# A change to a kernel

A Trainium2 kernel in Tile. Each change is traced through the code before it is run; then its result is given, and at the end why.

## The inputs

From the reference program:

~~~python
D_MODEL = 1024
BATCH = 1
SEQ = 512
DEPTH = 1
HEAD_DIM = 64
N_HEADS = D_MODEL // HEAD_DIM
DIL_HEADS = N_HEADS // 2
SB_HEADS = N_HEADS - DIL_HEADS
DIL_WIDTH = DIL_HEADS * HEAD_DIM
SB_WIDTH = SB_HEADS * HEAD_DIM
QKV_WIDTH = 3 * DIL_WIDTH + 3 * SB_WIDTH
DILATED_BRANCHES = ((128, 1), (512, 4), (2048, 16))
ROPE_DIM = HEAD_DIM // 4
ROPE_THETA = 500000.0
Q_BLOCK = 128
PEER_HEADS = 8
N_SUBKEYS = 128
N_EXPERTS = N_SUBKEYS * N_SUBKEYS
PEER_KEY_DIM = 256
PEER_TOPK = 16
TOKEN_BLOCK = 128
LN_EPS = 1e-5
DEEPNORM_ALPHA = (2.0 * DEPTH) ** 0.25
DEEPNORM_BETA = (8.0 * DEPTH) ** -0.25
kernel_name = "hybrid_dilated_stickbreak_peer_deepnorm"
_drawn_inputs = setup_inputs
def setup_inputs(seed: int = 0) -> dict:
    key = jax.random.key(seed)
    ks = jax.random.split(key, 12)
    f32 = jnp.float32
    x = jax.random.normal(ks[0], (BATCH, SEQ, D_MODEL), f32)
    col_scale = jnp.concatenate([
        jnp.ones((2 * DIL_WIDTH,), f32), jnp.full((DIL_WIDTH,), DEEPNORM_BETA, f32),
        jnp.ones((2 * SB_WIDTH,), f32), jnp.full((SB_WIDTH,), DEEPNORM_BETA, f32)])
    w_in = jax.random.normal(ks[1], (DEPTH, D_MODEL, QKV_WIDTH), f32) * (D_MODEL ** -0.5) * col_scale
    w_out = jax.random.normal(ks[2], (DEPTH, D_MODEL, D_MODEL), f32) * (D_MODEL ** -0.5) * DEEPNORM_BETA
    ln1_g = 1.0 + 0.02 * jax.random.normal(ks[3], (DEPTH, D_MODEL), f32)
    ln1_b = 0.02 * jax.random.normal(ks[4], (DEPTH, D_MODEL), f32)
    peer_wq = jax.random.normal(ks[5], (DEPTH, D_MODEL, PEER_HEADS * PEER_KEY_DIM), f32) * (D_MODEL ** -0.5)
    peer_sub_keys = jax.random.normal(ks[6], (DEPTH, PEER_HEADS, 2, N_SUBKEYS, PEER_KEY_DIM // 2), f32) \
        * ((PEER_KEY_DIM // 2) ** -0.5)
    peer_u = jax.random.normal(ks[7], (DEPTH, N_EXPERTS, D_MODEL), f32) * (D_MODEL ** -0.5)
    peer_v = jax.random.normal(ks[8], (DEPTH, N_EXPERTS, D_MODEL), f32) * DEEPNORM_BETA * (PEER_HEADS ** -0.5)
    ln2_g = 1.0 + 0.02 * jax.random.normal(ks[9], (DEPTH, D_MODEL), f32)
    ln2_b = 0.02 * jax.random.normal(ks[10], (DEPTH, D_MODEL), f32)
    return {"x": x, "w_in": w_in, "w_out": w_out, "ln1_g": ln1_g, "ln1_b": ln1_b,
            "peer_wq": peer_wq, "peer_sub_keys": peer_sub_keys, "peer_u": peer_u,
            "peer_v": peer_v, "ln2_g": ln2_g, "ln2_b": ln2_b}
def setup_inputs(seed=0):
    import zlib
    import numpy as np
    out = dict(_drawn_inputs(seed))
    spreads = {}
    factors = {}
    for name, (base, spread) in spreads.items():
        noise = np.random.default_rng([zlib.crc32(name.encode()), seed]).standard_normal(out[name].shape)
        drawn = base * np.exp(spread * noise) if base else spread * noise
        out[name] = __import__('jax').numpy.asarray(drawn.astype(out[name].dtype))
    for name, factor in factors.items():
        out[name] = (out[name] * factor).astype(out[name].dtype)
    return out
~~~

## The kernel

This version passes the check below. Parts that the changes do not touch are left out, as marked.

~~~python
from contextlib import ExitStack
from itertools import cycle
import numpy as np
import concourse.bass as bass
import concourse.tile as tile
from concourse import mybir
from concourse._compat import with_exitstack
F32 = mybir.dt.float32
F32R = mybir.dt.float32r
BF16 = mybir.dt.bfloat16
I32 = mybir.dt.int32
U32 = mybir.dt.uint32
AF = mybir.ActivationFunctionType
OP = mybir.AluOpType
AX = mybir.AxisListType
PSUM = bass.MemoryType.PSUM
P = 128
S = 512
D = 1024
KD = D // P
NT = S // P
HD = 64
NH = 8
PH = 8
TOPK = 16
NSEL = PH * TOPK
ALPHA = float(np.float32(2.0 ** 0.25))
EPS = 1e-5
NEG = -1.0e30
FMIN = -3.0e38
CUTS = [16, 8, 5, 4, 3, 2, 2, 2] + [1] * 8
OFFS = [sum(CUTS[:i]) for i in range(16)]
NCAND = sum(CUTS)
def make_consts():
# ... lines 35 to 43 left out
    for delta in range(NT - 1, -1, -1):
        d = delta * P + t - s
        mult = ((d >= 0) & (d <= 128)).astype(np.float64) + ((d >= 0) & (d % 4 == 0)) + ((d >= 0) & (d % 16 == 0))
        with np.errstate(divide="ignore"):
            blocks.append(np.where(mult > 0, -np.log(mult), -NEG))
    mask_a = np.concatenate(blocks, axis=1).astype(np.float32)
    mask_b = np.where(t < s, 0.0, NEG).astype(np.float32)
# ... lines 51 to 58 left out
    w[r, r] = 2 * i
    w[32 + r, r] = w[64 + r, r] = -1
    w[96] = -(i * i // P * P)
    w[97] = 1 - i * i % P
    w = w.reshape(P, 32 * P).astype(mybir.dt.np(BF16))
    return {"c_w": w, "c_cs": cs, "c_maska": mask_a, "c_maskb": mask_b, "c_tri": tri, "c_small": small,
            "c_ident": np.eye(P, dtype=np.float32)}
PARTS = (0,), (1, 2, 3)
SPAN = slice(0, P), slice(P, S)
ND = S - 2 * P
GRP = 16
NG32 = ND // GRP
CG = 8
TG = 4
LEAD = 36
KT = 6
MIXB = (6, 4, 4)
PRE0 = 72
QGATH = 3
QH = 2
PRE1 = 7
GSTEP = 24
GBUF = 3
GB1, GB2, GB3 = 5, 4, 2
NG = 4 * P
GEND = P - 12
PLAIN = (98, 102, 106, 110, 114)
VX = P - LEAD + 2
WBUF = 4
GST = 64
MAGIC = 12582912.0
PRE = 2 * P - 8
@with_exitstack
def build(ctx, nc, tc, a):
    def open_pool(stack, name, side, bufs=1, space=None):
        kw = {"space": space} if space is not None else {}
        return stack.enter_context(tc.tile_pool(name=name, bufs=bufs, side=side, **kw))
    const = open_pool(ctx, "const", "left")
    keep = open_pool(ctx, "keep", "left")
    ps_h = open_pool(ctx, "ps_h", "left", 2, PSUM)
    front = ctx.enter_context(ExitStack())
    ps_f = open_pool(front, "ps_f", "right", 1, PSUM)
    gat = open_pool(ctx, "gat", "right")
    rqs = ExitStack()
    rp = open_pool(rqs, "rp", "right")
    xsp = open_pool(rqs, "xsp", "right")
    wsp = open_pool(rqs, "wsp", "right")
    rq = open_pool(rqs, "rq", "right")
    g3 = open_pool(rqs, "g3", "right")
    wst = open_pool(ctx, "wst", "left", 2)
    qs = ExitStack()
    qkv = open_pool(qs, "qkv", "left")
# ... lines 111 to 113 left out
    def high(pool, src, shape, nm, bufs=2):
        hi = pool.tile(shape, F32R, name=nm + "h", bufs=bufs)
        lo = pool.tile(shape, F32R, name=nm + "l", bufs=bufs)
        nc.scalar.activation(hi, src, AF.Copy)
        return hi, lo
    def low(src, parts):
        nc.vector.tensor_sub(parts[1], src, parts[0].bitcast(F32))
    def mm3(ps, ah, al, bh, bl, first, last, **kw):
        nc.tensor.matmul(ps, ah, bh, start=first, stop=False, **kw)
        nc.tensor.matmul(ps, ah, bl, start=False, stop=False, **kw)
        nc.tensor.matmul(ps, al, bh, start=False, stop=last, **kw)
    def wload(src, shape):
        w = wst.tile(shape, F32, name="w", bufs=WBUF)
        nc.sync.dma_start(w, src)
        parts = high(wsp, w, shape, "w")
        low(w, parts)
        return parts
    mm_banks = cycle(("m0", "m1", "m2"))
    def bank(nm):
        if nm == "mm":
            nm = next(mm_banks)
        return (ps_h if nm == "h" else ps_f).tile([P, 512], F32, name=nm, bufs=2 if nm == "h" else 1)
    def half_stats(r, st, i):
        nc.vector.bn_stats(st[:, i], r[:, i * 512:(i + 1) * 512])
    def stats_tile():
        return keep.tile([P, 2, 6], F32, name="st", bufs=4)
    def stats(st):
        s_ = stats_steps(st)
        next(s_)
        return next(s_)
    def stats_steps(st):
        mv = keep.tile([P, 2], F32, name="mv", bufs=2)
        nc.vector.bn_aggr(mv, st.rearrange("p a b -> p (a b)"))
        w = keep.tile([P, 4], F32, name="lw", bufs=2)
        nc.vector.tensor_scalar_add(w[:, 0:1], mv[:, 1:2], EPS)
        nc.scalar.activation(w[:, 1:2], w[:, 0:1], AF.Ln)
        nc.scalar.activation(w[:, 2:3], w[:, 1:2], AF.Exp, scale=-0.5)
        yield mv
        nc.vector.tensor_mul(w[:, 3:4], w[:, 2:3], w[:, 2:3])
        nc.vector.tensor_mul(w[:, 3:4], w[:, 3:4], w[:, 0:1])
        nc.vector.tensor_scalar(w[:, 3:4], w[:, 3:4], -0.5, 1.5, op0=OP.mult, op1=OP.add)
        nc.vector.tensor_mul(w[:, 2:3], w[:, 2:3], w[:, 3:4])
        yield mv, w[:, 2:3]
    def transpose4(src, nm="tr"):
        tr = bank(nm).rearrange("p (j t) -> p j t", j=4)
        for j in range(4):
            nc.tensor.transpose(tr[:, j], src[:, j * P:(j + 1) * P], ident)
        return tr
    nc.scalar.preload_act_table_set("natural_log_exp_and_others")
    ones = const.tile([P, 1], F32, name="ones")
    nc.vector.memset(ones, 1.0)
    x2 = keep.tile([P, NT, D], F32, name="x2")
    gate0 = keep.tile([P, NSEL], F32, name="gate0")
    eidx = [[keep.tile([P, NSEL // 2], I32, name=f"eidx{t}{e}") for e in range(2)] for t in range(2)]
    hg = keep.tile([P, NSEL], F32, name="hg")
    gate1 = keep.tile([P, NSEL], F32, name="gate1")
    hg1 = keep.tile([P, NSEL], F32, name="hg1")
    gd = tc.dram_tile([P, P // CG - 1, NG32 - 1, CG, GRP], F32, name="gd")
    xh = xsp.tile([P, KD, S - P], F32R, name="x2h")
    xl = xsp.tile([P, KD, S - P], F32R, name="x2l")
    x0f = xsp.tile([P, KD, P], F32, name="x0f")
    o0f = xsp.tile([P, KD, P], F32, name="o0f")
    kA = qkv.tile([P, 4, S], F32, name="kA")
    kB = qkv.tile([P, 4, S], F32, name="kB")
    qA, qB = {}, {}
    v = qkv.tile([P, NT, D], F32, name="v")
    ident = const.tile([P, P], F32, name="c_ident")
    cs = qw.tile([P, NT, 32], F32, name="c_cs")
    small = const.tile([P, 48 + P], F32, name="c_small")
    iota = small[:, 48:]
    smallb = const.tile([P, 48], BF16, name="smallb")
    def xs(tb, k):
        sl = slice((tb - 1) * P, tb * P)
        return xh[:, k, sl], xl[:, k, sl]
    def split_x(k, t):
        nc.scalar.activation(xh[:, k], t, AF.Copy)
        nc.vector.tensor_sub(xl[:, k], t, xh[:, k].bitcast(F32))
    def rotary(q, tb):
        c_ = cs[:, tb, None, :]
        t1 = qw.tile([P, NH, 16], F32, name="t1")
        t2 = qw.tile([P, NH, 16], F32, name="t2")
        nc.vector.tensor_mul(t1, q[:, :, 0:16], c_[:, :, 0:16].to_broadcast([P, NH, 16]))
        nc.vector.tensor_mul(t2[:, :, 0:8], q[:, :, 8:16], c_[:, :, 16:24].to_broadcast([P, NH, 8]))
        nc.vector.tensor_mul(t2[:, :, 8:16], q[:, :, 0:8], c_[:, :, 24:32].to_broadcast([P, NH, 8]))
        nc.vector.tensor_add(q[:, :, 0:16], t1, t2)
    def turn(q, dst):
        tr = bank("tr").rearrange("p (j t) -> p j t", j=4)
        for j in range(4):
            nc.tensor.transpose(tr[:, j], q[:, 2 * j:2 * j + 2].rearrange("p h d -> p (h d)"), ident)
        nc.scalar.activation(dst, tr, AF.Copy)
    GROUPS = ("rot", kA, 1.0), ("tok", 0, 1.0), ("rot", qA, -0.125), ("t", kB, 1.0), ("t", qB, 0.125), ("tok", 512, 1.0)
    def target(g, pair):
        dst = GROUPS[g][1]
        if isinstance(dst, dict):
            dst[pair] = qkv.tile([P, 4, len(PARTS[pair]) * P], F32, name=f"q{'AB'[dst is qB]}{pair}")
            return dst[pair]
        return dst if isinstance(dst, int) else dst[:, :, SPAN[pair]]
    def scaled(tb, kind, scale, ps):
        q = qw.tile([P, NH, HD], F32, name="q", bufs=2)
        nc.scalar.activation(q.rearrange("p h d -> p (h d)"), ps, AF.Copy, scale=scale)
        if kind == "rot":
            rotary(q, tb)
        return q
    def place_tok(tb, kind, dst, scale, ps):
        if kind == "tok":
            nc.scalar.activation(v[:, tb, dst:dst + 512], ps, AF.Copy)
            return
        turn(scaled(tb, kind, scale, ps), dst)
    def project_block0():
        late = {}
        n = 0
        for g, (kind, _, scale) in enumerate(GROUPS):
            dst = target(g, 0)
            ps = bank("mm")
            wd, kn = (256, 4) if kind == "t" else (512, 2)
            for i in range(4):
                ch, kq = (i // 2, i % 2) if kind == "t" else (0, i)
                w = wst.tile([P, kn, wd], F32, name="w", bufs=WBUF)
                src = a["w_in"][g, i].rearrange("p (k c) -> p k c", k=kn)
                if g == i == 0:
                    for k in range(2):
                        (nc.scalar, nc.sync)[k].dma_start(w[:, k], src[:, k])
                        (nc.sync, nc.scalar)[k].dma_start(x0f[:, 2 * k:2 * k + 2], a["x0T"][:, 2 * k:2 * k + 2])
                    nc.sync.dma_start(x0f[:, 4:], a["x0T"][:, 4:])
                else:
                    nc.sync.dma_start(w, src)
                for k in range(kn):
                    kk = kn * kq + k
                    nc.tensor.matmul(ps[:, ch * wd:(ch + 1) * wd], x0f[:, kk], w[:, k], start=kk == 0, stop=kk == KD - 1)
                n += 1
                if n in late:
                    turn(*late.pop(n))
                yield
            if g == 0:
                for t, n_ in ((ident, "c_ident"), (cs, "c_cs"), (small, "c_small")):
                    nc.gpsimd.dma_start(t, a[n_])
            if kind == "tok":
                place_tok(0, kind, dst, scale, ps)
            else:
                late[n + (2 if kind == "rot" else 1)] = scaled(0, kind, scale, ps), dst
    def project_in():
        tbs = PARTS[1]
        n = len(tbs)
        split = {}
        def ahead(m):
            if m < 4 * len(GROUPS):
                kn, wd = (4, 256) if GROUPS[m // 4][0] == "t" else (2, 512)
                split[m] = wload(a["w_in"][m // 4, m % 4].rearrange("p (k c) -> p k c", k=kn), [P, kn, wd])
        for g, (kind, _, scale) in enumerate(GROUPS):
            dst = target(g, 1)
            pst = None if kind == "t" else [bank("mm") for _ in range(n)]
            wd, kn = (256, 4) if kind == "t" else (512, 2)
            for i in range(4):
                ch, kq = (i // 2, i % 2) if kind == "t" else (0, i)
                if g == 0:
                    for k in range(2):
                        t = qw.tile([P, 3 * P], F32, name="xt", bufs=2)
                        nc.sync.dma_start(t, a["xT"][:, 2 * kq + k, P:])
                        split_x(2 * kq + k, t)
                if g == i == 0:
                    ahead(0)
                    yield
                ahead(4 * g + i + 1)
                wh, wl = split.pop(4 * g + i)
                if kind == "t" and kq == 0:
                    pst = [bank("mm") for _ in range(2)]
                for k in range(kn):
                    kk = kn * kq + k
                    if kind == "t":
                        for j in range(2):
                            sl = slice(j * P, (j + 1) * P)
                            mm3(pst[j][:, :n * P], wh[:, k, sl], wl[:, k, sl], xh[:, kk], xl[:, kk], kk == 0, kk == KD - 1)
                    else:
                        for t in range(n):
                            mm3(pst[t], *xs(tbs[t], kk), wh[:, k], wl[:, k], kk == 0, kk == KD - 1)
                    if k < kn - 1:
                        yield
                if kind == "t" and kq == 1:
                    for j in range(2):
                        nc.scalar.activation(dst[:, 2 * ch + j], pst[j][:, :n * P], AF.Copy, scale=scale)
                yield
            if kind != "t":
                for t in range(n):
                    place_tok(tbs[t], kind, dst if kind == "tok" else dst[:, :, t * P:(t + 1) * P], scale, pst[t])
    def group(tb):
        st = {"po": bank("h")}
        for n_ in ("nm", "z", "rz"):
            st[n_] = work.tile([P, NH], F32, name=n_, bufs=3)
        return st
    def head_a(tb, h, st, tag):
# ... lines 304 to 308 left out
        s_ = work.tile([P, 512], F32, name="su", bufs=5)
        nc.vector.tensor_tensor_reduce(s_[:, :n], ps[:, :n], maska[:, (3 - tb) * P:], 1.0, 3.0e38,
                                       op0=OP.add, op1=OP.min, accum_out=st["nm"][:, h:h + 1])
        yield
        nc.scalar.activation(s_[:, :n], s_[:, :n], AF.Exp, bias=st["nm"][:, h:h + 1], scale=-1.0, accum_out=st["z"][:, h:h + 1])
        yield
        tr = ps.rearrange("p (b t) -> p b t", b=4)
        for kb in range(tb + 1):
            nc.tensor.transpose(tr[:, kb], s_[:, kb * P:(kb + 1) * P], ident)
        yield
        pT = s_.rearrange("p (b t) -> p b t", b=4)
        nc.scalar.activation(pT[:, :tb + 1], tr[:, :tb + 1], AF.Copy)
        yield
        for kb in range(tb + 1):
            nc.tensor.matmul(st["po"][:, h * HD:(h + 1) * HD], pT[:, kb], v[:, kb, h * HD:(h + 1) * HD], start=kb == 0, stop=kb == tb)
        yield
    def head_b(tb, h, st, tag):
# ... lines 326 to 334 left out
        u = work.tile([P, 512], F32, name="su", bufs=5)
# ... lines 336 to 338 left out
        yield
        nc.vector.scalar_tensor_tensor(u[:, :n], zf, 0.0, u[:, :n], op0=OP.max, op1=OP.add)
        yield
        nc.tensor.matmul(zf, tri, u[:, :n], start=False, stop=tb == 0, skip_group_check=True)
# ... lines 343 to 347 left out
        at = u.rearrange("p (b t) -> p b t", b=4)
# ... lines 349 to 351 left out
    def close_a(st):
        o = work.tile([P, 512], F32, name="o", bufs=3)
        nc.vector.reciprocal(st["rz"], st["z"])
        nc.vector.tensor_mul(o.rearrange("p (h d) -> p h d", h=NH), st["po"].rearrange("p (h d) -> p h d", h=NH), st["rz"][:, :, None].to_broadcast([P, NH, HD]))
        return o
    def close_b(st):
        o = work.tile([P, 512], F32, name="o", bufs=3)
        nc.scalar.activation(o, st["po"], AF.Copy)
        return o
    def heads(tb, done, one, close, k0):
        st = group(tb)
        for h in range(NH):
            for _ in one(tb, h, st, next(tags)):
                pass
            yield
        done.append((close(st), tb, k0))
    def heads_a(tb, done):
        return heads(tb, done, head_a, close_a, 0)
    def heads_b(tb, done):
        return heads(tb, done, head_b, close_b, 4)
    def xcol(tb, ks):
        return x1[:, ks] if tb == 1 else xf[:, ks, (tb - 2) * P:(tb - 1) * P]
    def place(done):
        for o, tb, k0 in done:
            tr = transpose4(o)
            if tb:
                nc.scalar.activation(xcol(tb, slice(k0, k0 + 4)), tr, AF.Copy)
                continue
            nc.scalar.activation(o0f[:, k0:k0 + 4], tr, AF.Copy)
        done.clear()
    def epilogue(kind, tb, st):
        o = (close_a if kind == "a" else close_b)(st)
        yield
        place([(o, tb, 0 if kind == "a" else 4)])
        yield
    def four_a(g, st, tag):
# ... lines 388 to 393 left out
        u, w = (work.tile([P, 512], F32, name="su", bufs=5).rearrange("p (i t) -> p i t", i=4) for _ in range(2))
        nc.vector.tensor_add(u, ps, maska[:, None, 3 * P:].to_broadcast([P, 4, P]))
        nc.vector.tensor_reduce(st["nm"][:, hs], u, axis=AX.X, op=OP.min)
        nc.vector.tensor_sub(u, u, st["nm"][:, hs, None].to_broadcast([P, 4, P]))
        nc.scalar.activation(u, u, AF.Exp, scale=-1.0)
# ... lines 399 to 409 left out
    def four_b(g, st, tag):
# ... lines 411 to 418 left out
        u = work.tile([P, 512], F32, name="su", bufs=5)
        nc.scalar.activation(u, zf, AF.Abs)
        nc.scalar.activation(u, u, AF.Exp, scale=-1.0)
        nc.scalar.activation(u, u, AF.Ln, bias=ones)
        nc.vector.scalar_tensor_tensor(u, zf, 0.0, u, op0=OP.max, op1=OP.add)
        yield
        nc.tensor.matmul(zf, tri, u, start=False, stop=True, skip_group_check=True)
# ... lines 426 to 431 left out
    def x0(ks):
        return x0f[:, ks]
    def until(main, side, ratio):
        n = 0
        for _ in main:
            n += 1
            while n >= ratio:
                n -= ratio
                next(side, None)
    def chain(*steps):
        for s_ in steps:
            yield from s_
    def run(*steps):
        ratio = steps[-1] if isinstance(steps[-1], tuple) else (1,) * len(steps)
        for _ in mix(*steps[:len(ratio)], ratio):
            pass
    def mix(*steps):
        ratio = steps[-1]
        live = [(s_, r) for s_, r in zip(steps, ratio)]
        while live:
            for s_, r in list(live):
                for _ in range(r):
                    if next(s_, s_) is s_:
                        live.remove((s_, r))
                        break
                    yield
    def head(steps, n):
        for _ in range(n):
            if next(steps, steps) is steps:
                return
            yield
    sts = {}
    top, topi = {}, {}
    def add_out(tb, c, ps):
        sl = slice(c * 512, (c + 1) * 512)
        nc.vector.scalar_tensor_tensor(x2[:, tb, sl], x2[:, tb, sl], ALPHA, ps, op0=OP.mult, op1=OP.add)
        if c == 0:
            sts[tb] = stats_tile()
        half_stats(x2[:, tb], sts[tb], c)
    def wraw(src, shape):
        w = wst.tile(shape, F32, name="w", bufs=WBUF)
        nc.sync.dma_start(w, src)
        return w
    def first_out(kq):
        for c in range(2):
            if c not in psf:
                psf[c] = bank(("h", "mm")[c])
            w = wraw(a["w_out"][c, kq], [P, 2, 512])
            for k in range(2):
                kk = 2 * kq + k
                nc.tensor.matmul(psf[c], o0f[:, kk], w[:, k], start=kk == 0, stop=kk == KD - 1)
            if kq == 3:
                add_out(0, c, psf[c])
            yield
    psf = {}
    wo, ln1 = {}, []
    def load_out():
        for c in range(2):
            for kq in range(4):
                wo[c, kq] = wop.tile([P, 2, 512], F32, name=f"wo{c}{kq}")
                nc.scalar.dma_start(wo[c, kq], a["w_out"][c, kq])
                yield
        for n in ("ln1_g", "ln1_b"):
            ln1.append(wop.tile([P, D], F32, name=n))
            nc.scalar.dma_start(ln1[-1], a[n].to_broadcast([P, D]))
            yield
    def project_out(tb):
        for c in range(2):
            ps = bank(("m2", "tr")[c])
            for kq in range(4):
                for k in range(2):
                    kk = 2 * kq + k
                    nc.tensor.matmul(ps, xcol(tb, kk), wo[c, kq][:, k], start=kk == 0, stop=kk == KD - 1)
                yield
            if c == 0:
                yield
            add_out(tb, c, ps)
    def normalize(tb):
        t = [] if tb == 0 else ln1
        if tb == 0:
            for n in ("ln1_g", "ln1_b"):
                t.append(wst.tile([P, D], F32, name="w", bufs=WBUF))
                nc.sync.dma_start(t[-1], a[n].to_broadcast([P, D]))
        r = x2[:, tb]
        s_ = stats_steps(sts[tb])
        mv = next(s_)
        halves = [slice(g * 512, (g + 1) * 512) for g in range(2)]
        for sl in halves:
            nc.vector.scalar_tensor_tensor(r[:, sl], r[:, sl], mv[:, 0:1], t[0][:, sl], op0=OP.subtract, op1=OP.mult)
        if tb:
            yield
        mv, rs = next(s_)
        for sl in halves:
            nc.vector.scalar_tensor_tensor(r[:, sl], r[:, sl], rs, t[1][:, sl], op0=OP.mult, op1=OP.add)
        yield
        if tb > 1:
            yield
        for g in range(2):
            tr = transpose4(r[:, g * 512:(g + 1) * 512], ("tr", "m2" if tb else "a")[g])
            ks = slice(4 * g, 4 * g + 4)
            if tb:
                nc.scalar.activation(xcol(tb, ks), tr, AF.Copy)
            else:
                nc.scalar.activation(x0(ks), tr, AF.Copy)
        yield
    def topk16(tb, i, sc):
        for _ in topk_ops(tb, i, sc):
            pass
    def topk_ops(tb, i, sc):
        s2 = rq.tile([P, P], F32, name="s2", bufs=3)
        nc.vector.max(top[tb][:, i, 0:8], sc)
        yield
        nc.vector.max_index(topi[tb][:, i, 0:8], top[tb][:, i, 0:8], sc)
        yield
        nc.vector.match_replace(s2, top[tb][:, i, 0:8], sc, FMIN)
        yield
        nc.vector.max(top[tb][:, i, 8:16], s2)
        yield
        nc.vector.max_index(topi[tb][:, i, 8:16], top[tb][:, i, 8:16], s2)
        yield
    def keys(c):
        skT = rq.tile([P, 2, P], F32, name="skT", bufs=2)
        nc.sync.dma_start(skT, a["skT"][:, 2 * c:2 * c + 2])
        return skT
    def tops(tbs):
        for tb in tbs:
            p = r1 if tb == 1 else rp
            top[tb] = p.tile([P, 16, 16], F32, name=f"top{tb}")
            topi[tb] = p.tile([P, 16, 16], U32, name=f"topi{tb}")
    def query_first():
        tops((0,))
        ws = [wraw(a["peer_wq"][:, 0, kh], [P, 4, 256]) for kh in range(2)]
        for c in range(8):
            skT = keys(c)
            sc = rq.tile([P, 3, P], F32, name="sc", bufs=2)
            for j in range(2):
# ... lines 568 to 571 left out
                qT = rq.tile([P, 3 * P], F32, name="qT", bufs=2)[:, :P]
# ... lines 573 to 582 left out
    def load_q(c):
        if c < 8:
            for kh in range(2):
                wqt[c, kh] = wq.tile([P, 4, 256], F32, name="wq", bufs=4)
                nc.sync.dma_start(wqt[c, kh], a["peer_wq"][:, c, kh])
            skt[c] = keys(c)
    def q_mm(it, tbs):
        c, j = it // 2, it % 2
        fresh = it not in qps
        if fresh:
            qps[it] = bank("ab"[j])[:, :3 * P]
        for kk in range(KD):
            w = wqt[c, kk // 4][:, kk % 4, j * P:(j + 1) * P]
            rows = [(slice(P, 3 * P), xf[:, kk])] if 2 in tbs else []
            if 1 in tbs:
                rows.append((slice(0, P), x1[:, kk]))
            for n, (sl, x_) in enumerate(rows):
                nc.tensor.matmul(qps[it][:, sl], w, x_, start=fresh and kk == n == 0, stop=kk == KD - 1, skip_group_check=True)
    def q_copy(it):
        qts[it] = rq.tile([P, 3 * P], F32, name="qT", bufs=2)
        nc.scalar.activation(qts[it], qps.pop(it), AF.Copy)
    def q_scores(it):
        qT, skT = qts.pop(it), skt[it // 2]
        psc = bank(("m0", "m1")[it % 2])[:, :3 * P]
        for t in range(3):
            sl = slice(t * P, (t + 1) * P)
            nc.tensor.matmul(psc[:, sl], qT[:, sl], skT[:, it % 2], start=True, stop=True)
        scs[it] = rq.tile([P, 3, P], F32, name="sc", bufs=3)
        nc.scalar.activation(scs[it].rearrange("p t n -> p (t n)"), psc, AF.Copy)
    def route_steps(tb, h0=0, n=PH):
        hs = slice(h0, h0 + n)
        ks = slice(h0 * 16, (h0 + n) * 16)
        NK = n * 16
        def rt(shape, nm, dt=F32):
            return rq.tile(shape, dt, name=nm, bufs=1)
# ... lines 618 to 630 left out
        def best_ops(h):
            c2 = rq.tile([P, NCAND], F32, name="c2", bufs=2)
            nc.vector.max(best[:, h, 0:8], cand[:, h])
            yield
            nc.vector.max_index(posu[:, h, 0:8], best[:, h, 0:8], cand[:, h])
            yield
            nc.vector.match_replace(c2, best[:, h, 0:8], cand[:, h], FMIN)
            yield
            nc.vector.max(best[:, h, 8:16], c2)
            yield
            nc.vector.max_index(posu[:, h, 8:16], best[:, h, 8:16], c2)
            yield
# ... lines 643 to 665 left out
        HS = H2 * 16
        big = [P, H2, 16, 16]
        for e in range(n // H2):
            sl = slice(e * HS, (e + 1) * HS)
            geb = rt([P, HS, 16], "eq", BF16)
            nc.vector.tensor_tensor(geb, posb[:, sl, None].to_broadcast([P, HS, 16]), smallb[:, None, 0:16].to_broadcast([P, HS, 16]), op=OP.is_ge)
            yield
            ge = (rq if tb else wst).tile([P, HS, 16], F32, name="w", bufs=1 if tb else WBUF)
# ... lines 674 to 681 left out
        nc.vector.reciprocal(gz, gz)
        nc.vector.tensor_scalar(i1, bo, 1.0 / 64.0, MAGIC, op0=OP.mult, op1=OP.add)
        nc.vector.tensor_mul(gt_, gt_, gz[:, :, None].to_broadcast([P, n, 16]))
        nc.vector.tensor_scalar(i1, i1, MAGIC, None, op0=OP.subtract)
        nc.vector.scalar_tensor_tensor(bob, i1, 64.0, bo, op0=OP.mult, op1=OP.subtract)
        if tb > 1:
            parts = rt([P, 3, NK], "parts", BF16)
# ... lines 689 to 691 left out
            rows = rp.tile([P, NT, P], BF16, name="rows", bufs=2)
            nc.vector.memset(rows[96:], 1.0)
        for e in range(n // H2):
            sl = slice(e * HS, (e + 1) * HS)
            eq = rt([P, HS, 16], "eq", BF16)
            nc.vector.tensor_tensor(eq, bob[:, sl, None].to_broadcast([P, HS, 16]), smallb[:, None, 32:48].to_broadcast([P, HS, 16]), op=OP.is_equal)
            yield
            if tb > 1 and e == 0:
# ... lines 700 to 710 left out
        if tb < 2:
            for e in range(h0 // H2, (h0 + n) // H2):
                sl = slice(e * HS - h0 * 16, (e + 1) * HS - h0 * 16)
                nc.vector.scalar_tensor_tensor(eidx[tb][e], i1[:, sl], float(P), i2[:, sl], op0=OP.mult, op1=OP.add)
            return
        tr = bank("tr").rearrange("p (j t) -> p j t", j=4)
        for j, s_ in enumerate((i2, gt_.rearrange("p h k -> p (h k)"))):
            nc.tensor.transpose(tr[:, j], s_, ident)
        sg = rp.tile([P, 2, P], F32, name="sg", bufs=2)
        nc.scalar.activation(sg, tr[:, :2], AF.Copy)
        gate[tb] = rows, sg
        yield
    def load_x2():
        for tb in range(NT):
            nc.sync.dma_start(x2[:, tb], a["x"][tb * P:(tb + 1) * P])
            yield
    gus = {}
    yg = []
    g2 = []
    sets = (gate0, hg), (gate1, hg1)
    def gather(n):
        tb, kind, j = n // (2 * P), n // P % 2, n % P
        if n < PRE0:
            pool, nm, more = g3, "g3", GB3
        else:
            pool, nm, more = (g2[0], "g2", GB2) if g2 else (None, None, 0)
        if n % (GB1 + more) < GB1:
            pool, nm, more = gat, "g", GB1
        u = pool.tile([P, D], F32, name=nm, bufs=more)
        nc.gpsimd.indirect_dma_start(out=u, out_offset=None, in_=a["peer_v" if kind else "peer_u"],
                                     in_offset=bass.IndirectOffsetOnAxis(ap=eidx[tb][j // 64][:, j % 64:j % 64 + 1], axis=0))
        return u
    closing = []
    def close_dots():
        for tb in closing:
            nc.scalar.activation(sets[tb][1], sets[tb][1], AF.Gelu)
            if tb == 0:
                nc.scalar.preload_act_table_set("natural_log_exp_and_others")
        closing.clear()
    def gather_use(n, u):
        tb, kind, j = n // (2 * P), n // P % 2, n % P
        gate_, hs = sets[tb]
        x = x2[:, tb]
        if kind == 0:
            nc.vector.scalar_tensor_tensor(u, u, 1.0, x, op0=OP.mult, op1=OP.mult, accum_out=hs[:, j:j + 1])
            if j == P - 1:
                closing.append(tb)
# ... lines 758 to 764 left out
        else:
            acc = (x, yg[0])[j % 2]
            nc.vector.scalar_tensor_tensor(acc, u, hs[:, j:j + 1], acc, op0=OP.mult, op1=OP.add)
        if kind and j == P - 1:
            nc.vector.tensor_add(x, x, yg[0])
    done = issued = 0
    limit = 0
    def gathers(n):
        nonlocal done, issued
        while done < n:
            ahead_ = GB1 + (GB2 if g2 else GB3 if issued < PRE0 else 0)
            while issued < min(done + ahead_ - 1, limit):
                gus[issued] = gather(issued)
                issued += 1
            gather_use(done, gus.pop(done))
            done += 1
            yield
    pb = project_block0()
    with tc.manual_schedule():
        run(head(pb, 12))
    def wcl(name, shape):
        t = work.tile(shape, F32, name=name, bufs=1)
        nc.gpsimd.dma_start(t, a[name])
        return t
    maska = wcl("c_maska", [P, NT * P])
    tri = wcl("c_tri", [P, P])
    maskbf = work.tile([P, 512], F32, name="su", bufs=5)[:, :P]
    nc.gpsimd.dma_start(maskbf, a["c_maskb"])
    identb = work.tile([P, P], BF16, name="identb", bufs=1)
    nc.vector.tensor_copy(identb, ident)
    nc.vector.tensor_copy(smallb, small[:, :48])
    maskb = work.tile([P, P], BF16, name="maskb", bufs=1)
    nc.vector.tensor_copy(maskb, maskbf)
    mones = work.tile([P, P], F32, name="mones", bufs=1)
# ... lines 799 to 801 left out
    NS = len(steps)
    sps, hot, hot2, gps, stages = {}, {}, {}, {}, {}
    def same(s):
        if s < NS:
            tb, t = steps[s]
            sps[s] = bank(("m1", "m2")[s % 2])
            nc.tensor.matmul(sps[s], gate[tb][0][:, t // 32], cw[:, t % 32 * P:(t % 32 + TG) * P], start=True, stop=True)
    def one_hot_2(s):
        if s < NS:
            tb, t = steps[s]
            hot2[s] = gb.tile([P, TG, P], F32, name="o2")
            nc.vector.tensor_tensor(hot2[s], gate[tb][1][:, 0, t:t + TG, None].to_broadcast([P, TG, P]),
                                    iota[:, None, :].to_broadcast([P, TG, P]), op=OP.is_equal)
    def gated(s):
        if s < NS:
            tb, t = steps[s]
            hot[s] = gb.tile([P, TG, P], F32, name="o1", bufs=GBUF)
            ps = sps.pop(s)
            for j in range(TG):
                nc.scalar.activation(hot[s][:, j], ps[:, j * P:(j + 1) * P], AF.Relu, scale=gate[tb][1][:, 1, t + j:t + j + 1])
    def g_mm(s):
        o1, o2 = hot.pop(s), hot2.pop(s)
        gps[s] = bank(("a", "b", "m0")[s % 3])
        for j in range(TG):
            nc.tensor.matmul(gps[s][:, j * P:(j + 1) * P], o2[:, j], o1[:, j], start=True, stop=True)
    def g_out(s):
        gi, t0 = s * TG // GRP, s * TG % GRP
        if t0 == 0:
            stages[0] = stg.tile([P, P, GRP], F32, name="stage") if gi < NG32 - 1 else glast
        nc.scalar.activation(stages[0][:, :, t0:t0 + TG], gps.pop(s).rearrange("p (j i) -> p i j", j=TG), AF.Copy)
        if t0 + TG == GRP and gi < NG32 - 1:
            for i, e in ((CG, GST), (GST, P)):
                nc.sync.dma_start(gd[:, i // CG - 1:e // CG - 1, gi], stages[0][:, i:e].rearrange("p (g c) t -> p g c t", c=CG))
            nc.scalar.activation(gts[0][:, gi], stages[0][:, :CG], AF.Copy)
    def load_u(c):
        if c < P:
            us[c] = wst.tile([P, KD, P], F32, name="w", bufs=WBUF)
            nc.sync.dma_start(us[c], a["uT"][c])
    def gelu(c, ps):
        if c % 2 == 0:
            gls[c // 2] = up.tile([P, 2, ND], F32, name="gl", bufs=LEAD // 2 + 2)
        nc.scalar.activation(gls[c // 2][:, c % 2], ps[:, :ND], AF.Gelu)
    hps = {}
    def h_part(c, k0, k1):
        if k0 == 0:
            hps[c] = ps_h.tile([P, 512], F32, name="h", bufs=2)
        for k in range(k0, k1):
            nc.tensor.matmul(hps[c][:, :ND], us[c][:, k], xf[:, k], start=k == 0, stop=k == KD - 1)
        if k1 == KD:
            del us[c]
    def h_mm(c):
        if c < P:
            h_part(c, 0, KD)
            gelu(c, hps.pop(c))
    ahead = iter([(c, k) for c in range(LEAD) for k in range(KD)])
    def run_ahead(n):
        out = None
        for _ in range(n):
            nxt_ = next(ahead, None)
            if nxt_ is None:
                break
# ... lines 863 to 868 left out
        if out is not None:
            gelu(out, hps.pop(out))
    proj = project_in()
    xload = load_x2()
    with tc.manual_schedule():
        def go(steps, n=1):
            run(head(steps, n))
        st = group(0)
        a0, a1 = (four_a(g, st, "ab"[g]) for g in range(2))
# ... lines 878 to 901 left out
        go(b1)
        run(pb)
        pf = chain(*(first_out(kq) for kq in range(4)))
        go(b0)
        go(pf)
# ... lines 907 to 913 left out
        place([(o, 0, 4)])
        run(pf)
        norm = normalize(0)
        next(norm)
        go(proj, 2)
        run(norm)
        run(xload)
    tags = cycle("ab")
    first = query_first()
    run(head(first, 4))
    run(first, route_steps(0, 0, 4), (1, 6))
    rest = []
    limit = PRE0 + GB1 - 1
    early = gathers(PRE0)
    until(mix(route_steps(0, 4, 4), head(early, PRE1), (2, 1)), proj, 1)
    run(head(early, 12), head(proj, 8), (3, 2))
    tasks = [("b", tb, h) for tb in (3, 2, 1) for h in range(NH)]
    NTASK = len(tasks)
    live, sts_, after = {}, {}, []
    def begin(j):
        kind, tb, h = tasks[j]
        if h == 0:
            sts_[tb] = group(tb)
        live[j] = head_b(tb, h, sts_[tb], ("a", "b", "m0", "m1")[j % 4])
    def go(j):
        if 0 <= j < NTASK:
            next(live[j])
    def first_new():
        for j, n in ((0, 3), (1, 2)):
            begin(j)
            for _ in range(n):
                go(j)
            yield
    run(early, proj, chain(*(heads_a(tb, rest) for tb in PARTS[1]), first_new()), MIXB)
    qws.close()
    rqs.close()
    xf = open_pool(ctx, "xfp", "right").tile([P, KD, 2 * P], F32, name="xf")
    g2.append(open_pool(ctx, "g2", "right"))
    yg.append(g2[0].tile([P, D], F32, name="yg"))
# ... lines 953 to 955 left out
    x1 = open_pool(wqs, "x1p", "right").tile([P, KD, P], F32, name="x1")
    wos = ExitStack()
    wop = open_pool(wos, "wop", "right")
    limit = 2 * P
    gs = gathers(NG)
    def load_g(c):
        if c < P and c % CG == 0:
            gts[c // CG] = gtp[c // CG % 2].tile([P, NG32 - 1, CG, GRP], F32, name="gt")
            if c:
                nc.sync.dma_start(gts[c // CG], gd[:, c // CG - 1])
    def plain(c):
        return c - c % 2 in PLAIN
    gtp, vq, vb, took = [], [], [], {}
    def slot(c):
        if c < VX:
            return c % 3
        if plain(c):
            return 5 + c % 2
        return (3, 4, VX % 3, (VX + 1) % 3, (VX + 2) % 3)[(c - VX - sum(plain(i) for i in range(VX, c))) % 5]
    def load_v(c):
        key = slot(c)
        if took.get(key) in vs or key >= len(vb):
            return False
        took[key] = c
        vs[c] = vb[key]
        nc.sync.dma_start(vs[c], a["peer_v"][c * P:(c + 1) * P])
        return True
    with tc.manual_schedule():
        def take(n):
            for _ in head(gs, n):
                pass
        fill = iter(())
        lo_ = load_out()
        run(head(lo_, 2))
        for i in range(1, NTASK + 2):
            next(lo_, None)
# ... lines 992 to 1008 left out
            if 2 <= i < 5:
                place([rest.pop(0)])
            if i >= 2:
                go(i - 2)
# ... lines 1013 to 1015 left out
            if (fill_at := {NH + 3: 3, 2 * NH + 3: 2}.get(i)):
                fill = chain(fill, project_out(fill_at), normalize(fill_at))
            if i == 2 * NH:
                for c in range(3):
# ... lines 1020 to 1035 left out
        for _ in head(po1, 4):
            take(1)
        run(fill)
        for _ in po1:
            take(1)
# ... lines 1041 to 1047 left out
        take(1)
        run(norm)
        wos.close()
        for it in range(18):
# ... lines 1052 to 1070 left out
        glast = open_pool(ctx, "gls", "left").tile([P, P, GRP], F32, name="glast")
        gtp.append(open_pool(ctx, "gt0", "left"))
        vq.append(open_pool(ctx, "vq0", "left"))
        vb.extend(vq[0].tile([P, D], F32, name=f"v{n}") for n in range(2))
# ... lines 1075 to 1078 left out
        cw = gb.tile([P, 32 * P], BF16, name="cw", bufs=1)
# ... lines 1080 to 1095 left out
            load_v(n)
        for s in range(NS):
            same(s + 2)
            gated(s + 1)
            one_hot_2(s + 1)
            if next(third, third) is third:
                if s % 2 == 0 or next(late, late) is late:
                    run(head(gs, 1))
            g_mm(s)
            if s:
                g_out(s - 1)
            run_ahead(1 + (s % 2 == 0))
        run(late)
        limit = NG
        g_out(NS - 1)
        rqs.close()
        sgs.close()
        gtp.append(open_pool(ctx, "gt1", "left"))
        vq.append(open_pool(ctx, "vq1", "left"))
        vb.append(vq[1].tile([P, D], F32, name="v2"))
        load_v(2)
        vp = open_pool(ctx, "vp", "left", 2)
        def split_v(c, part=3):
            if c < P and not plain(c):
                if part & 1:
                    k = c % 3 if c >= P - 9 else 0
                    if k:
                        pool, nm, n = ((gat, "g", GB1), (g2[0], "g2", GB2))[k - 1]
                        vsp[c] = [pool.tile([P, D], F32R, name=nm, bufs=n) for _ in range(2)]
                    else:
                        vsp[c] = [vp.tile([P, D], F32R, name="v" + s_, bufs=3) for s_ in "hl"]
                    nc.scalar.activation(vsp[c][0], vs[c], AF.Copy)
                if part & 2:
                    low(vs.pop(c), vsp[c])
        for c, k in ahead:
            if k == 0:
                load_u(c + 3)
            h_part(c, k, KD)
            if c - 1 in hps:
                gelu(c - 1, hps.pop(c - 1))
            for _ in range(KD - 1 - k):
                next(ahead)
            for _ in head(gs, 3):
                pass
        gelu(LEAD - 1, hps.pop(LEAD - 1))
        split_v(0)
        front.close()
        ps_y = open_pool(ctx, "ps_y", "right", 1, PSUM)
        yps = [[ps_y.tile([P, 512], F32, name=f"y{t}{h}") for h in range(2)] for t in range(2)]
        def act_prep(c, n, part=3):
            if part & 1:
                gl = gls[c // 2][:, c % 2:c % 2 + n]
                g4 = gl.rearrange("p n (a b) -> p n a b", b=GRP)
                nc.vector.tensor_mul(g4[:, :, :-1], g4[:, :, :-1], gts[c // CG][:, :, c % CG:c % CG + n].rearrange("p a n b -> p n a b"))
                nc.vector.tensor_mul(gl[:, :, ND - GRP:], gl[:, :, ND - GRP:], glast[:, c:c + n])
                if plain(c):
                    for i in range(n):
                        acts[c + i] = gl[:, i],
                    return
                if c >= P - 12:
                    ah, al = (up.tile([P, 2, ND], F32R, name="gl", bufs=LEAD // 2 + 2) for _ in range(2))
                else:
                    hl = vp.tile([P, 2, 2 * ND], F32R, name="a", bufs=2)
                    ah, al = hl[:, :, :ND], hl[:, :, ND:]
                nc.scalar.activation(ah, gl, AF.Copy)
                for i in range(n):
                    acts[c + i] = ah[:, i], al[:, i]
                pre_a[c] = ah, al, gl
            if part & 2 and c in pre_a:
                ah, al, gl = pre_a.pop(c)
                nc.vector.tensor_sub(al, gl, ah.bitcast(F32))
        def y_mm(t, c, halves=(0, 1)):
            if plain(c):
                terms = (acts[c][0][:, t * P:(t + 1) * P], vs.pop(c) if t else vs[c]),
            else:
                ah, al = (x_[:, t * P:(t + 1) * P] for x_ in acts[c])
                vh, vl = vsp[c]
                terms = (ah, vh), (ah, vl), (al, vh)
            for n, (s_, w_) in enumerate(terms):
                for hf in halves:
                    nc.tensor.matmul(yps[t][hf], s_, w_[:, hf * 512:(hf + 1) * 512],
                                     start=c == 0 and n == 0, stop=c == P - 1 and n == len(terms) - 1)
        def final(tb):
            sls = [slice(hf * 512, (hf + 1) * 512) for hf in range(2)]
            st = stats_tile()
            if tb < 2:
                y = x2[:, tb]
                for hf in range(2):
                    half_stats(y, st, hf)
                yield
            else:
                y = vb[tb + 1]
                for hf, sl in enumerate(sls):
                    nc.vector.scalar_tensor_tensor(y[:, sl], x2[:, tb, sl], ALPHA, yps[tb - 2][hf], op0=OP.mult, op1=OP.add)
                    half_stats(y, st, hf)
                    yield
            s_ = stats_steps(st)
            mv = next(s_)
            for sl in sls:
                nc.vector.scalar_tensor_tensor(y[:, sl], y[:, sl], mv[:, 0:1], ln2[0][:, sl], op0=OP.subtract, op1=OP.mult)
            yield
            mv, rs = next(s_)
            for sl in sls:
                nc.vector.scalar_tensor_tensor(y[:, sl], y[:, sl], rs, ln2[1][:, sl], op0=OP.mult, op1=OP.add)
                (nc.gpsimd if tb < 2 else nc.sync).dma_start(a["out"][tb * P:(tb + 1) * P, sl], y[:, sl])
                yield
        pre_a = {}
        act_prep(0, 2)
        todo2 = iter(())
        def spent(b, e):
            return sum(1 if c < P - LEAD - 2 else 0.5 if c < P - LEAD else 0.2 if c < P - LEAD + 2 else 0.38 for c in range(b, e))
        pre = done
        nxt = {"v": 1, "a": 2, "l": 3}
        def loads(last):
            while nxt["l"] <= min(last, P - 1) and load_v(nxt["l"]):
                nxt["l"] += 1
        def upto(kind, last, use):
            now = list(range(nxt[kind], min(last, P - 1) + 1))
            nxt[kind] += len(now)
            for c in now:
                use(c)
            return now
        def upto_a(last):
            now = []
            while nxt["a"] <= min(last, P - 1):
                c = nxt["a"]
                n = 2
                nxt["a"] += n
                act_prep(c, n, 1)
                now.append((c, n))
            return now
        def split_all(c):
            ext = max(0, c - (P - 11))
            nv = upto("v", min(c + 5, c + 1 + (c > P - LEAD) + ext, nxt["l"] - 1), lambda k: split_v(k, 1))
            na = upto_a(c + 1 + max(0, ext - 1))
            for k in nv:
                split_v(k, 2)
            for k in na:
                act_prep(*k, 2)
        for c in range(P - KT):
            split_all(c)
            goal = min(NG, pre - (-(NG - pre) * spent(0, c) // spent(0, GEND)))
            if done < goal:
                for _ in gathers(int(goal)):
                    pass
                if done == NG:
                    todo2 = chain(todo2, final(1))
            next(todo2, None)
            h_mm(c + LEAD)
            close_dots()
            for t in range(2):
                y_mm(t, c)
            load_u(c + LEAD + 3)
            load_g(c + (4 if c < P - LEAD - 6 else 7))
            if P - LEAD - 3 <= c < P - LEAD - 1:
                vb.append(wst.tile([P, D], F32, name="w", bufs=WBUF))
            if c == P - LEAD - 1:
                vb.extend(xf.rearrange("p (h k) t -> h p (k t)", h=2)[h] for h in range(2))
            loads(nxt["v"] + (2 if c < P - LEAD - 3 else 7))
            if c == P - LEAD + 3:
                todo2 = chain(final(0), todo2)
            if c == P - LEAD:
                nc.scalar.preload_act_table_set("natural_log_exp_and_others")
                ln2 = []
                for n in ("ln2_g", "ln2_b"):
                    ln2.append(wst.tile([P, D], F32, name="w", bufs=WBUF))
                    nc.sync.dma_start(ln2[-1], a[n].to_broadcast([P, D]))
        for c in range(P - KT, P):
            split_all(c)
            loads(P)
        run(todo2)
        for t in range(2):
            for hfs in ((0, 1),) if t == 0 else ((0,), (1,)):
                for c in range(P - KT, P):
                    y_mm(t, c, hfs)
            run(final(t + 2))
def by_tile(w, g):
    if g in (3, 4):
        return w.reshape(2, 4, P, 2, 256).transpose(3, 0, 2, 1, 4).reshape(4, P, 1024)
    return w.reshape(4, 2, P, 512).transpose(0, 2, 1, 3).reshape(4, P, 1024)
def layout(inputs):
    f = {k: np.asarray(v) for k, v in inputs.items()}
    x = f["x"].reshape(S, D)
    arr = {
        "x": x,
        "xT": x.T.reshape(KD, P, S).transpose(1, 0, 2),
        "x0T": x[:P].T.reshape(KD, P, P).transpose(1, 0, 2),
        "w_in": np.stack([by_tile(f["w_in"].reshape(D, 6, 512)[:, g], g) for g in (1, 2, 0, 4, 3, 5)]),
        "w_out": f["w_out"].reshape(4, 2, P, 2, 512).transpose(3, 0, 2, 1, 4),
        "peer_wq": f["peer_wq"].reshape(2, 4, P, 8, 256).transpose(2, 3, 0, 1, 4),
        "skT": f["peer_sub_keys"].reshape(16, P, P).transpose(2, 0, 1),
        "peer_u": f["peer_u"].reshape(P * P, D),
        "peer_v": f["peer_v"].reshape(P * P, D),
        "uT": f["peer_u"].reshape(P, P, KD, P).transpose(0, 3, 2, 1),
    }
    for n in ("ln1_g", "ln1_b", "ln2_g", "ln2_b"):
# ... lines 1292 to 1294 left out
def kernel(**inputs):
    import concourse.bacc as bacc
    from concourse.bass_utils import run_bass_kernel_spmd
    nc = bacc.Bacc("TRN2", target_bir_lowering=False, num_devices=1)
    arrays = layout(inputs)
    aps = {n: nc.dram_tensor(n, v.shape, mybir.dt.from_np(v.dtype), kind="ExternalInput").ap() for n, v in arrays.items()}
    aps["out"] = nc.dram_tensor("out", (S, D), F32, kind="ExternalOutput").ap()
    with tile.TileContext(nc) as tc:
        build(nc, tc, aps)
    r = run_bass_kernel_spmd(nc, [arrays], core_ids=[0])
    return r.results[0]["out"].reshape(1, S, D)
~~~

## The check

Each version is built for the chip and then run in the instruction-level simulator with its race detector on. The run must end, and the outputs must be finite and agree with the reference within bounds. A version can fail by a data race, a semaphore race, a deadlock, NaN or inf, wrong values, a read of memory that it has not written, or a refusal by the build. The simulator fills memory that was never written with NaN and refuses most reads of bytes that still belong to an earlier tile. Tile gives a tile its slot at its first write; tiles of one tag take their slots in the order in which the code first writes them, while other ready work may be reordered; a deadlock over slots is found when the kernel is built. The race detector takes semaphore waits and drains, with what follows from them, as order. Queue order serves between TensorE's matmuls and transposes, except in the row-tile case below; on another engine it does not order a compute instruction's write after an earlier compute instruction's read, whatever the distance. It also counts as data races, when nothing orders them, two engines on one PSUM bank and 32-partition quadrant, reads included; two matmuls from different row tiles of one tiling mode into one bank and quadrant; and two Pool instructions in which different Q7 cores both read or both write the same 16 partitions, the cores being counted from each operand's start partition. A wait on an engine's compute instruction covers its earlier compute instructions. Most reads of SBUF or PSUM bytes last written under another tensor's name are refused, padding included.

## Change 1, to the kernel above

~~~diff
--- before.py
+++ after.py
@@ -81,8 +81,8 @@
 GBUF = 3
 GB1, GB2, GB3 = 5, 4, 2
 NG = 4 * P
-GEND = P - 12
-PLAIN = (98, 102, 106, 110, 114)
+GEND = P - 10
+PLAIN = (102, 106, 110, 114, 118)
 VX = P - LEAD + 2
 WBUF = 4
 GST = 64
@@ -149,8 +149,7 @@
         nc.scalar.activation(w[:, 1:2], w[:, 0:1], AF.Ln)
         nc.scalar.activation(w[:, 2:3], w[:, 1:2], AF.Exp, scale=-0.5)
         yield mv
-        nc.vector.tensor_mul(w[:, 3:4], w[:, 2:3], w[:, 2:3])
-        nc.vector.tensor_mul(w[:, 3:4], w[:, 3:4], w[:, 0:1])
+        nc.vector.scalar_tensor_tensor(w[:, 3:4], w[:, 2:3], w[:, 0:1], w[:, 2:3], op0=OP.mult, op1=OP.mult)
         nc.vector.tensor_scalar(w[:, 3:4], w[:, 3:4], -0.5, 1.5, op0=OP.mult, op1=OP.add)
         nc.vector.tensor_mul(w[:, 2:3], w[:, 2:3], w[:, 3:4])
         yield mv, w[:, 2:3]
@@ -254,11 +253,6 @@
     def project_in():
         tbs = PARTS[1]
         n = len(tbs)
-        split = {}
-        def ahead(m):
-            if m < 4 * len(GROUPS):
-                kn, wd = (4, 256) if GROUPS[m // 4][0] == "t" else (2, 512)
-                split[m] = wload(a["w_in"][m // 4, m % 4].rearrange("p (k c) -> p k c", k=kn), [P, kn, wd])
         for g, (kind, _, scale) in enumerate(GROUPS):
             dst = target(g, 1)
             pst = None if kind == "t" else [bank("mm") for _ in range(n)]
@@ -270,11 +264,9 @@
                         t = qw.tile([P, 3 * P], F32, name="xt", bufs=2)
                         nc.sync.dma_start(t, a["xT"][:, 2 * kq + k, P:])
                         split_x(2 * kq + k, t)
+                wh, wl = wload(a["w_in"][g, i].rearrange("p (k c) -> p k c", k=kn), [P, kn, wd])
                 if g == i == 0:
-                    ahead(0)
                     yield
-                ahead(4 * g + i + 1)
-                wh, wl = split.pop(4 * g + i)
                 if kind == "t" and kq == 0:
                     pst = [bank("mm") for _ in range(2)]
                 for k in range(kn):
@@ -527,7 +519,7 @@
         if tb > 1:
             yield
         for g in range(2):
-            tr = transpose4(r[:, g * 512:(g + 1) * 512], ("tr", "m2" if tb else "a")[g])
+            tr = transpose4(r[:, g * 512:(g + 1) * 512], "tr" if g == 0 else ("a", "m0", "m0", "m2")[tb])
             ks = slice(4 * g, 4 * g + 4)
             if tb:
                 nc.scalar.activation(xcol(tb, ks), tr, AF.Copy)
@@ -1203,7 +1195,7 @@
         act_prep(0, 2)
         todo2 = iter(())
         def spent(b, e):
-            return sum(1 if c < P - LEAD - 2 else 0.5 if c < P - LEAD else 0.2 if c < P - LEAD + 2 else 0.38 for c in range(b, e))
+            return sum(1 if c < P - LEAD - 4 else 0.2 if c < P - LEAD + 2 else 0.5 for c in range(b, e))
         pre = done
         nxt = {"v": 1, "a": 2, "l": 3}
         def loads(last):
@@ -1238,8 +1230,6 @@
             if done < goal:
                 for _ in gathers(int(goal)):
                     pass
-                if done == NG:
-                    todo2 = chain(todo2, final(1))
             next(todo2, None)
             h_mm(c + LEAD)
             close_dots()
@@ -1263,7 +1253,7 @@
         for c in range(P - KT, P):
             split_all(c)
             loads(P)
-        run(todo2)
+        run(todo2, final(1))
         for t in range(2):
             for hfs in ((0, 1),) if t == 0 else ((0,), (1,)):
                 for c in range(P - KT, P):
~~~

### Trace

1. Hunks in order.
 - `GEND` goes from 116 to 118. `PLAIN` goes from pairs 98, 102, 106, 110, 114 to pairs 102, 106, 110, 114, 118 (gather pace, `slot`, tags "g", "g2", "vh", "vl", "a", "gl").
 - `stats_steps`: two `tensor_mul` become one `scalar_tensor_tensor` on tile "lw".
 - `project_in`: the `ahead`/`split` lookahead goes and `wload` stands at its use (tags "w", "wh", "wl").
 - `normalize`: the second transpose bank for tb=1 and tb=2 goes from m2 to m0. tb=0 keeps "a" and tb=3 keeps m2.
 - `spent`: new weights.
 - `final(1)` leaves the loop and runs at the end in `run(todo2, final(1))`.

2. Statistics. The new line computes `(w2 * w0) * w2`, which is rs·var·rs, the old product up to rounding. The operands are [P,1] fp32 in SBUF, all from partition 0, with `w[:, 0:1]` as pointer scalar. The form matches the kernel's other `scalar_tensor_tensor` calls. w0 comes from `tensor_scalar_add` and w2 from the Exp, both before the first yield, and Tile orders both. Legal and equal.

3. `project_in`. Does an unread tile or a changed yield count appear? `wload` now runs for (g, i), then the g==i==0 yield, then the k loop, so the yield count is unchanged and `go(proj, 2)` ends at the same place. The "w" tile is read by `high` and `low` inside `wload`, before any yield, so it is never held across `normalize(0)`, which takes two of the four "w" buffers. The "wh"/"wl" tags have two buffers and now one live pair instead of two. The shapes [P,4,256] and [P,2,512] follow `kind` as before. The later `ahead = iter(...)` is a different name in `build`. No slot cycle can come from holding less.

4. Pace. Weights are 1 for c<88, 0.2 for 88..93, 0.5 after. spent(0,118) = 88 + 1.2 + 12 = 101.2. At c=118 the ratio is 1 and `min(NG, ...)` caps any float excess, so done reaches 512 at c=118. The loop runs to c=121, so every gather is used.

5. Do late gathers meet `split_v`, which borrows "g" and "g2" from c=119 on? Let N = 512-pre. After c=116, floor(N/101.2) gathers remain, at most 2 for N below 303; after c=117, floor(N·0.5/101.2), at most 1. The earlier consumption gives an estimate for N of about 256 or less; the bounds above need only N below 303. All 512 are issued by then. Gather 511 has 511%9=7 and 510 has 6, both in g2; the last "g" tiles are 504..508, already used.

6. The chunks that borrow. The old first one was 119, whose tiles would be requested at c=117. Now `plain(119)` is true (119-1=118), so `split_v(119)` does nothing. At c=118, ext=1 and v runs to 121: 120 takes vp, 121%3=1 takes two "g" tiles, whose old gathers are finished. At c=119, 122%3=2 takes two "g2" tiles after done=512. At c=120, 125 takes the other two. At c=122, 127 needs a fifth and sixth "g" tile, and `y_mm` of 121 came at c=121. No gather tile still to be used is needed by an earlier instruction.

7. v slots with the new PLAIN. Non-plain chunks from 94 cycle 3,4,1,2,0: 94→3, 95→4, 96→1, 97→2, 98→0, 99→3, 100→4, 101→1, 104→2, 105→0, 108→3, 109→4, 112→1, 113→2, 116→0, 117→3, 120→4, 121→1, 122→2, 123→0, 124→3, 125→4, 126→1, 127→2. Plain chunks use 5 and 6.

8. Does `loads` keep ahead of use, given that it stops in order?
 - c=94 loads 101, 102, 103. c=95 loads 104, c=96 loads 105. 106 waits for slot 5 until `y_mm(1, 102)` pops 102.
 - c=102 loads 106; c=103 loads 107, 108, 109. 108 is split at c=106.
 - c=107 loads 111, 112, 113; 112 is split at c=110. c=111 loads 115, 116, 117; 116 is split at c=114.
 - c=114 loads 118; c=115 loads 119 to 124. c=118 splits 120, 121 and loads 125, 126. c=119 splits 122, 123 and loads 127.
 Every chunk is loaded in an earlier trip than its split or use. Slots 5 and 6 are halves of `xf`, whose last matmul is h_mm(127) at c=91; the first plain load is at c=94.

9. Tags in vp and up. "vh" order near the end is 113, 116, 117, 120, 123, 126. 120 at c=118 replaces 113, 123 at c=119 replaces 116, 126 at c=121 replaces 117: all consumed. "a" now has 98: its tile at c=97 replaces that of 94, used by c=95. For 118 `act_prep` returns before taking "gl" tiles, so ten extra "gl" tiles are asked for instead of twelve. Chunks 118 and 119 lie below P-KT=122, so `y_mm` still runs t=0 then t=1 with both halves, and the pop at t=1 is right.

10. `final(1)`. `run` sees no tuple and uses ratio (1,1). `final(0)` entered `todo2` at c=95 and is exhausted by about c=101; `mix` drops a finished generator. x2[:, 1] is complete at c=118, ln2 was loaded at c=92, and "mv", "lw", "st" have two, two and four buffers. `final(2)` and `final(3)` use vb[3] and vb[4], last holding 124 and 125, both split by c=120. Order and data hold.

11. Gelu for tb=1. With n=384 crossed in one trip, `close_dots()` in the loop body could come after a weighted use. Lines 758 to 764 of `gather_use` are left out, so how that is handled is not visible. The crossing lies well before c=92, and the old pace could cross inside a trip too; nothing printed shows a dependence on the trip.

12. Bank m0 for tb=1. `q_scores` also uses m0, but it multiplies all three token blocks and needs x1 from `normalize(1)`, so it comes after `run(norm)`. `project_out` uses m2 and tr. m0 has no holder there in the printed lines.

13. Bank m0 for tb=2. `head_b` task j uses m0 for j%4==2, so 18 and 22 matter. The fill for tb=2 joins at i=19. `project_out` takes nine nexts, `normalize` yields three times, and the transposes are in next 13. The final step of task 22 is `go(i - 2)` at i=24, and after that m0 is free. Two fill nexts per trip, from i=20 on, put the transposes after the loop's last trip, i=25, which is clear. A rate of three would put them near i=23, inside task 22, and in manual order could cycle. The lines that advance `fill` are left out, so this stays open.

14. Does the old m2 choice give a bound? `head(po1, 4)` leaves m2 open until `add_out`, but `add_out` is on VectorE and does not wait for the old transposes, so they could also come after that point. So this does not fix the trip. The new choice relieves m2.

15. Weighing. No printed line yields a fault. The gather pace and the PLAIN shift fit together: 119 no longer borrows a g2 tile while gathers remain. The riskiest new access is the tb=2 transpose into m0, which step 13 closes only if it comes after task 22 has let go of the bank; if not, a deadlock over slots could follow at build. The forecast is a pass, with that residue.

Verdict before the run: it passes the check (chance of passing: 82 in 100).

### Result

The version passed the check. It also gave the right result on a Trainium2 chip.

## Why change 1 passed

A near version deadlocked:

~~~text
DeadlockException: Deadlock detected!
Tile g2_11439 (needed by I-11447, InstTensorTensor from kernel.py::120) is waiting for a slot of tag 'g2' (without tag= or offset=, a tile's tag is its name) of pool 'g2' (bufs=4); all of that tag's slots are held by g2_11340, g2_11415, g2_11416, g2_11438.
If the tiles on a line above must be live at the same time, raise bufs= for their tag or give some of them another tag.
  line 1292, in kernel: with tile.TileContext(nc) as tc:
~~~

From that version to this one:

~~~diff
--- before.py
+++ after.py
@@ -82,5 +82,5 @@
 GB1, GB2, GB3 = 5, 4, 2
 NG = 4 * P
-GEND = P - 8
+GEND = P - 10
 PLAIN = (102, 106, 110, 114, 118)
 VX = P - LEAD + 2
@@ -1111,5 +1111,5 @@
             if c < P and not plain(c):
                 if part & 1:
-                    k = c % 3 if c >= P - 7 else 0
+                    k = c % 3 if c >= P - 9 else 0
                     if k:
                         pool, nm, n = ((gat, "g", GB1), (g2[0], "g2", GB2))[k - 1]
@@ -1196,5 +1196,5 @@
         todo2 = iter(())
         def spent(b, e):
-            return sum(1 if c < P - LEAD - 4 else 0.2 if c < P - LEAD + 2 else 0.45 for c in range(b, e))
+            return sum(1 if c < P - LEAD - 4 else 0.2 if c < P - LEAD + 2 else 0.5 for c in range(b, e))
         pre = done
         nxt = {"v": 1, "a": 2, "l": 3}
~~~

The easiest break is a "g2" slot borrowed by `split_v` while a gather tile is still unused. Under `manual_schedule`, `split_all(c)` precedes `gathers(int(goal))` in each trip. `GEND = P - 10` makes `done` 512 at c=118. Chunk 122 (122%3=2) takes its "g2" pair at c=119 and 125 takes the other pair at c=120, filling `GB2` = 4.

The near version had `GEND = P - 8`, so `done` reached 512 only in trip 120, after that trip's split. Its sum is 100.9, leaving floor(0.45N/100.9) gathers after c=119: one if N is 225 to 448. Gather 511 is in "g2" (511%9=7). The message fits: likely g2_11340 is gather 511, g2_11415 and g2_11416 are chunk 122's pair, g2_11438 is the high half of 125 and g2_11439 its low half, first written by `tensor_sub`. Gather 511's use comes later in the trip, and `y_mm` of 122 after the loop.

`P - 7` against `P - 9` changes nothing here: 119 is plain and 120%3=0. The 0.45 or 0.5 weight does not move the finishing trip. Deciding rule, from the message with the code: a tile waits for a slot of its tag, and here no holder's release came earlier in the written order.

The trace in hindsight. Step 6 decided it, with step 4's finish at c=118: 122 asks for "g2" only at c=119, "after done=512".

Step 7 holds, "120→4" included: sixteen non-plain chunks lie in 94..119, and 16%5=1 picks slot 4. Step 8's loads recount correctly.

Step 15 is false in "119 no longer borrows a g2 tile while gathers remain": the old kernel finished at c=116 and borrowed for 119 at c=117, so none remained.

The pass settles step 13's open m0 doubt as to the build. Steps 11 and 13 rested on left-out lines; step 5's N of "about 256 or less" was an estimate: the count gives 280, still below 303.

To carry over. When a change moves `GEND` or the chunks that borrow gather tags, compare, trip by trip and in written order, the last gather's use with each borrowed pair, counting every holder against that tag's bufs.
